# A change to a kernel

A Trainium2 kernel in Tile for eight cores. Each change is traced through the code before it is run; then its result is given, and at the end why.

## The inputs

From the reference program:

~~~python
D_MODEL = 1024
BATCH = 1
SEQ = 1024
DEPTH = 1
D_A = 2 * D_MODEL
CHUNK = 128
G_A = D_A // 128
N_HEADS_B = 8
HEAD_DIM_B = 128
D_B = N_HEADS_B * HEAD_DIM_B
PATTERNS = ((128, 1), (512, 4), (2048, 16))
N_SIDE = 64
BLK = 64
NEG = -1e30
EPS = 1e-6
SPLIT_WIDTHS = (D_A, D_A, D_A, D_B, D_B, D_B, D_B, D_MODEL, D_MODEL)
N_IN = sum(SPLIT_WIDTHS)
SPLIT_OFFS = tuple(int(o) for o in np.cumsum(SPLIT_WIDTHS)[:-1])
kernel_name = "hybrid_gmlp_dilated_attn_encoder"
_first_inputs = setup_float32
_narrow_inputs = setup_float32
_drawn_inputs = setup_float32
def setup_float32(seed: int = 0) -> dict:
    key = jax.random.key(0)
    ks = jax.random.split(key, 14)
    f32 = jnp.float32
    nrm = lambda k, shape, scale: jax.random.normal(k, shape, f32) * scale
    return {
        "x": jax.random.normal(ks[0], (BATCH, SEQ, D_MODEL), f32),
        "w_in": nrm(ks[1], (DEPTH, D_MODEL, N_IN), D_MODEL ** -0.5),
        "b_gate": nrm(ks[2], (DEPTH, 2 * D_MODEL), 0.02),
        "g_pre": 1.0 + nrm(ks[3], (DEPTH, D_MODEL), 0.02),
        "g_post": 1.0 + nrm(ks[4], (DEPTH, D_MODEL), 0.02),
        "sgu_ln_g": 1.0 + nrm(ks[5], (DEPTH, D_A), 0.02),
        "sgu_ln_b": nrm(ks[6], (DEPTH, D_A), 0.02),
        "w_spatial": nrm(ks[7], (DEPTH, G_A, CHUNK, CHUNK), CHUNK ** -0.5),
        "b_spatial": 1.0 + nrm(ks[8], (DEPTH, G_A, CHUNK), 0.1),
        "w_proj_a": nrm(ks[9], (DEPTH, D_A, D_MODEL), D_A ** -0.5),
        "w_proj_b": nrm(ks[10], (DEPTH, D_B, D_MODEL), D_B ** -0.5),
        "w_out": nrm(ks[11], (DEPTH, D_MODEL, D_MODEL), D_MODEL ** -0.5),
    }
def setup_float32(seed=0):
    import zlib
    import numpy as np
    out = dict(_first_inputs(seed))
    spreads = {}
    factors = {}
    for name, (base, spread) in spreads.items():
        noise = np.random.default_rng([zlib.crc32(name.encode()), seed]).standard_normal(out[name].shape)
        drawn = base * np.exp(spread * noise) if base else spread * noise
        out[name] = __import__('jax').numpy.asarray(drawn.astype(out[name].dtype))
    for name, factor in factors.items():
        out[name] = (out[name] * factor).astype(out[name].dtype)
    return out
def setup_float32(seed=0):
    out = dict(_narrow_inputs(seed))
    wider = {'b_gate': 11.25, 'g_post': 4.57, 'sgu_ln_g': 6.56, 'sgu_ln_b': 6.38}
    for name, times in wider.items():
        mean = out[name].mean()
        out[name] = (mean + times * (out[name] - mean)).astype(out[name].dtype)
    return out
def setup_float32(seed=0):
    import zlib
    import numpy as np
    out = dict(_drawn_inputs(seed))
    spreads = {}
    factors = {}
    for name, (base, spread) in spreads.items():
        noise = np.random.default_rng([zlib.crc32(name.encode()), seed]).standard_normal(out[name].shape)
        drawn = base * np.exp(spread * noise) if base else spread * noise
        out[name] = __import__('jax').numpy.asarray(drawn.astype(out[name].dtype))
    for name, factor in factors.items():
        out[name] = (out[name] * factor).astype(out[name].dtype)
    return out
def setup_inputs():
    return {k: jnp.asarray(v).astype(jnp.bfloat16) for k, v in setup_float32(0).items()}
~~~

## The kernel

This version passes the check below.

~~~python
import math
import numpy as np
import concourse.bass as bass
from concourse import mybir
from concourse.kernels.custom_comms.operand import DstId, remote_transfer
from concourse.libnrt import (
    PhysicalAddress,
    get_dma_mask_from_physical,
    logical_to_physical_core_id,
)
from concourse.kernels.custom_comms.mesh import (
    tile_mesh_allgather_device,
    tile_mesh_alltoall_device,
)
BF = mybir.dt.bfloat16
F32 = mybir.dt.float32
AF = mybir.ActivationFunctionType
OP = mybir.AluOpType
GROUPS = [list(range(8))]
D, S, NH = 1024, 1024, 8
DA = 2048
EPS = 1e-6
TW = 1920
ET = mybir.EngineType
def input_shard_spec():
    a8 = ("core_a", "core_b", "hbm")
    return {
        "sgu_ln_g": (None, a8),
        "sgu_ln_b": (None, a8),
        "w_spatial": (None, a8, None, None),
        "b_spatial": (None, a8, None),
    }
def bias_tables():
    z = np.arange(-1023, 1024)
    d = np.abs(z)
    cnt = (
        (d <= 64).astype(np.float64)
        + ((d % 4 == 0) & (d <= 256))
        + ((d % 16 == 0) & (d <= 1024))
    )
    out = np.empty((NH, 128, TW), np.float32)
    idx = np.arange(TW)[None, :] - 896 - np.arange(128)[:, None] + 1023
    for h in range(NH):
        slope = 2.0 ** (-8.0 * (h + 1) / NH)
        with np.errstate(divide="ignore"):
            f = np.where(cnt > 0, -slope * d + np.log(np.maximum(cnt, 1)), -1e30)
        out[h] = f.astype(np.float32)[np.clip(idx, 0, 2046)]
    return out
def rank0_route(arm):
    rank = arm.logical % 8
    dst = logical_to_physical_core_id(arm.logical - rank, arm.node_id_4, trn_type="TRN2")
    pa = PhysicalAddress.from_phys(dst)
    return rank, pa.rid, pa.pnc, get_dma_mask_from_physical(arm.pa.phys, dst)
def kernel(tc, ins, outs):
    nc = tc.nc
    V, A, P, T, SP = nc.vector, nc.scalar, nc.gpsimd, nc.tensor, nc.sync
    x = ins["x"][0]
    w_in = ins["w_in"][0]
    out = outs[0][0]
    tabs = nc.inline_tensor(bias_tables(), name="attn_bias")
    ident = nc.inline_tensor(np.eye(128, dtype=np.float32), name="ident")
    pid = nc.partition_id()
    with (
        tc.sbuf_pool(name="c", bufs=1) as c,
        tc.sbuf_pool(name="w2", bufs=2) as w2,
        tc.sbuf_pool(name="w3", bufs=3) as w3,
        tc.psum_pool(name="mm", bufs=4) as pm,
        tc.psum_pool(name="ps", bufs=2) as pss,
        tc.manual_schedule(engines={ET.PE, ET.Activation, ET.DVE}),
    ):
        A.preload_act_table_set("natural_log_exp_and_others")
        idf = c.tile([128, 128], F32, name="idf")
        A.dma_start(idf[:], ident[:, :])
        xall = c.tile([128, 8, 1024], BF, name="xall", tag="xall")
        xs = [xall[:, b, :] for b in range(8)]
        wi = w_in.rearrange("(p k) n -> p k n", p=128)
        def wload(name, off, width, **kw):
            t = c.tile([128, 4, 2, width], BF, name=name, **kw)
            SP.dma_start(t[:].rearrange("p j e n -> p (j e) n"), wi[:, :, bass.ds(pid * width + off, width)])
            return t
        def xload(b):
            SP.dma_start(xs[b], x[128 * b:128 * (b + 1), :])
        xload(0)
        g_pre = c.tile([128, 1024], BF, name="g_pre", tag="gpost")
        SP.dma_start(g_pre[:], ins["g_pre"][0:1, :].broadcast_to([128, 1024]))
        xload(1)
        w_va = wload("w_va", DA, 256)
        for b in range(2, 8):
            xload(b)
        w_u = wload("w_u", 0, 256)
        w_qk = c.tile([128, 2, 4, 2, 128], BF, name="w_qk")
        w_vz = c.tile([128, 2, 4, 2, 128], BF, name="w_vz")
        w_q, w_k, w_vb, w_zb = w_qk[:, 0], w_qk[:, 1], w_vz[:, 0], w_vz[:, 1]
        def hload(t, o):
            SP.dma_start(t.rearrange("p j e n -> p (j e) n"), wi[:, :, bass.ds(pid * 128 + 3 * DA + 1024 * o, 128)])
        hload(w_k, 1)
        hload(w_q, 0)
        hload(w_vb, 2)
        bias = c.tile([128, TW], F32, name="bias")
        SP.dma_start(bias[:], tabs[bass.ds(pid, 1), :, :].rearrange("o p x -> (o p) x"))
        w_z = wload("w_z", 2 * DA, 256)
        hload(w_zb, 3)
        ws = c.tile([128, 2, 128], BF, name="ws")
        SP.dma_start(ws[:], ins["w_spatial"][0].rearrange("g p q -> p g q"))
        bs = c.tile([1, 2, 128], BF, name="bs")
        SP.dma_start(bs[:], ins["b_spatial"][0:1, :, :])
        lng = c.tile([128, 256], BF, name="lng")
        SP.dma_start(lng[:], ins["sgu_ln_g"][0:1, :].broadcast_to([128, 256]))
        lnb = c.tile([128, 256], BF, name="lnb")
        SP.dma_start(lnb[:], ins["sgu_ln_b"][0:1, :].broadcast_to([128, 256]))
        bg = c.tile([128, 16], BF, name="bg")
        SP.dma_start(bg[:], ins["b_gate"][0].rearrange("(m p) -> p m", p=128), allow_slow_non_contiguous=True)
        w_gs, wpa, wpbs, wos = [], [], [], []
        def late(lst, name, tag, shape, src):
            t = c.tile(shape, BF, name=name, tag=tag)
            A.dma_start(t[:], src)
            lst.append(t)
        def ld_g(i):
            o = 3 * DA + 4 * 1024 + 512 * i
            late(w_gs, f"w_g{i}", f"w_g{i}", [128, 8, 512], wi[:, :, o:o + 512])
        def ld_pa(i):
            late(wpa, f"wpa{i}", f"wpa{i}", [128, 4, 1024], ins["w_proj_a"][0].rearrange("(k p) n -> p k n", p=128)[:, 4 * i:4 * i + 4, :])
        def ld_pb(i):
            late(wpbs, f"wpb{i}", ["w_va", "w_u", "w_qk", "w_z"][i], [128, 2, 1024],
                 ins["w_proj_b"][0].rearrange("(k p) n -> p k n", p=128)[:, 2 * i:2 * i + 2, :])
        def ld_o(i):
            late(wos, f"wo{i}", f"w_g{i}", [128, 4, 1024], ins["w_out"][0].rearrange("(k p) n -> p k n", p=128)[:, 4 * i:4 * i + 4, :])
        xown = c.tile([128, 1024], BF, name="xown")
        SP.dma_start(xown[:], x[bass.ds(pid * 128, 128), :])
        zero = c.tile([128, 512], BF, name="zero")
        V.memset(zero[:], 0.0)
        epsc = c.tile([128, 1], F32, name="epsc")
        V.memset(epsc[:], EPS)
        lhalf = c.tile([128, 1], F32, name="lhalf")
        V.memset(lhalf[:], math.log(0.5))
        ones = c.tile([1, 128], BF, name="ones")
        V.memset(ones[:], 1.0)
        bgh = c.tile([128, 16], F32, name="bgh")
        P.tensor_scalar(bgh[:], bg[:], 0.5, None, OP.mult)
        idb = c.tile([128, 128], BF, name="idb")
        P.tensor_copy(idb[:], idf[:])
        pw = pm.tile([128, 512], F32, name="mm")
        for i in range(11):
            T.matmul(pw[:], zero[:, 0:128], zero[:], start=True, stop=True)
        xT = c.tile([128, 4, 1024, 2], BF, name="xT")
        xTf = xT[:].rearrange("p j t e -> p j (t e)").bitcast(F32)
        vg = c.tile([128, 8, 256], BF, name="vg")
        vb = c.tile([128, 8, 128], BF, name="vb")
        st = c.tile([128, 8, 2], F32, name="st")
        junk = c.tile([128, 1024], BF, name="junk", tag="ya")
        junk2 = c.tile([128, 1024], BF, name="junk2", tag="yaT")
        ss = c.tile([128, 8], F32, name="ss")
        rr = c.tile([128, 8], F32, name="rr")
        def sumsq(b, eng):
            if eng is V:
                V.tensor_tensor_reduce(junk2[:], xs[b], xs[b], 1.0, 0.0, OP.mult, OP.add, ss[:, b:b + 1])
            else:
                A.activation(junk[:], xs[b], AF.Square, accum_out=ss[:, b:b + 1])
        def rms(lo, hi):
            A.activation(rr[:, lo:hi], ss[:, lo:hi], AF.Ln, bias=epsc[:], scale=1.0 / D)
            A.activation(rr[:, lo:hi], rr[:, lo:hi], AF.Exp, scale=-0.5)
        xn, pt = {}, {}
        def gmul(b, eng):
            xn[b] = w3.tile([128, 1024], BF, name=f"xn{b % 2}")
            eng.tensor_tensor(xn[b][:], xs[b], g_pre[:], OP.mult)
        def trans(b):
            V.tensor_scalar(xn[b][:], xn[b][:], rr[:, b:b + 1], None, OP.mult)
            pt[b] = pss.tile([128, 4, 128], F32, name="big")
            for j in range(4):
                T.transpose(pt[b][:, j, :], xn[b][:].bitcast(F32).rearrange("t (p j) -> t j p", j=4)[:, j, :], idf[:])
        def evac(b, eng):
            o = xTf[:, :, 128 * b:128 * (b + 1)]
            if eng is V:
                V.tensor_copy(o, pt[b][:])
            else:
                A.copy(o, pt[b][:])
        pvs = {}
        def v_a(b):
            if b % 2 == 0:
                pvs[b // 2] = pm.tile([128, 2, 256], F32, name="mm")
            pv = pvs[b // 2][:, b % 2, :]
            for j in range(4):
                for e in range(2):
                    T.matmul(pv, xT[:, j, 128 * b:128 * (b + 1), e], w_va[:, j, e, :],
                             start=(b % 2 == 0 and j + e == 0), stop=(j + e == 4), skip_group_check=True)
        def v_out(i):
            A.activation(vg[:, 2 * i:2 * i + 2, :], pvs[i][:], AF.Gelu_apprx_tanh)
        def v_stat(b):
            s6 = w2.tile([128, 6], F32, name="s6")
            V.bn_stats(s6[:], vg[:, b, :])
            V.bn_aggr(st[:, b, :], s6[:])
        sumsq(0, A)
        rms(0, 1)
        gmul(0, V)
        trans(0)
        evac(0, V)
        sumsq(1, A)
        rms(1, 2)
        gmul(1, V)
        gmul(3, P)
        v_a(0)
        trans(1)
        evac(1, V)
        sumsq(2, A)
        rms(2, 3)
        gmul(2, V)
        gmul(5, P)
        v_a(1)
        trans(2)
        evac(2, V)
        sumsq(3, A)
        sumsq(4, V)
        rms(3, 5)
        trans(3)
        v_a(2)
        evac(3, V)
        gmul(4, V)
        gmul(7, P)
        sumsq(5, A)
        rms(5, 6)
        trans(4)
        v_a(3)
        evac(4, V)
        trans(5)
        v_a(4)
        evac(5, V)
        gmul(6, V)
        sumsq(6, A)
        sumsq(7, A)
        rms(6, 8)
        trans(6)
        v_a(5)
        evac(6, V)
        trans(7)
        v_a(6)
        evac(7, V)
        v_a(7)
        for i in range(4):
            v_out(i)
            v_stat(2 * i)
            v_stat(2 * i + 1)
        m2 = c.tile([128, 8], F32, name="m2")
        V.tensor_tensor(m2[:], st[:, :, 0], st[:, :, 0], OP.mult)
        V.tensor_tensor(st[:, :, 1], st[:, :, 1], m2[:], OP.add)
        sta = c.tile([128, 8, 16], F32, name="sta")
        tile_mesh_allgather_device(
            tc, sta[:], st[:].rearrange("p b s -> p (b s)"), "R p f -> S p R f", replica_groups=GROUPS
        )
        xTo = c.tile([128, 4, 128, 2], BF, name="xTo")
        V.tensor_copy(
            xTo[:].rearrange("p j t e -> p j (t e)"),
            xT[:].rearrange("p j t e -> p j (t e)")[:, :, bass.ds(pid * 256, 256)],
        )
        def proj(w, m, h):
            p = pm.tile([128, 512], F32, name="mm")
            for j in range(4):
                for e in range(2):
                    T.matmul(
                        p[:], w[:, j, e, 128 * m:128 * (m + 1)], xT[:, j, 512 * h:512 * (h + 1), e],
                        start=(j + e == 0), stop=(j == 3 and e == 1),
                    )
            return p
        uz = c.tile([128, 2, 1024], BF, name="uz")
        zb = c.tile([128, 1024], BF, name="zb")
        for m in range(2):
            for h in range(2):
                p = proj(w_u, m, h)
                A.activation(uz[:, m, 512 * h:512 * (h + 1)], p[:], AF.Gelu_apprx_tanh)
                ld_g(2 * m + h)
        sum2 = c.tile([128, 16], F32, name="sum2")
        V.tensor_reduce(sum2[:], sta[:].rearrange("p r f -> p f r"), axis=mybir.AxisListType.X, op=OP.add)
        V.tensor_scalar(sum2[:], sum2[:], 0.125, None, OP.mult)
        mv = sum2[:].rearrange("p (b s) -> p b s", s=2)
        var = c.tile([128, 8], F32, name="var")
        V.tensor_tensor(var[:], mv[:, :, 0], mv[:, :, 0], OP.mult)
        V.tensor_tensor(var[:], mv[:, :, 1], var[:], OP.subtract)
        V.tensor_scalar(var[:], var[:], 0.0, EPS, OP.max, OP.add)
        A.preload_act_table_set("natural_log_exp_and_others")
        rstd = c.tile([128, 8], F32, name="rstd")
        A.activation(rstd[:], var[:], AF.Ln)
        A.activation(rstd[:], rstd[:], AF.Exp, scale=-0.5)
        for b in range(8):
            V.tensor_scalar(vg[:, b, :], vg[:, b, :], mv[:, b, 0:1], rstd[:, b:b + 1], OP.subtract, OP.mult)
        V.tensor_tensor(vg[:], vg[:], lng[:].unsqueeze(1).broadcast_to([128, 8, 256]), OP.mult)
        V.tensor_tensor(vg[:], vg[:], lnb[:].unsqueeze(1).broadcast_to([128, 8, 256]), OP.add)
        wsT = c.tile([128, 2, 128], BF, name="wsT")
        for g in range(2):
            p = pm.tile([128, 128], BF, name="mm")
            T.transpose(p[:], ws[:, g, :], idb[:])
            V.tensor_copy(wsT[:, g, :], p[:])
        qT = c.tile([128, 1024], BF, name="qT")
        kT = c.tile([128, 1024], BF, name="kT")
        for h in range(2):
            p = proj(w_k, 0, h)
            A.copy(kT[:, 512 * h:512 * (h + 1)], p[:])
            ld_pa(h)
        for h in range(2):
            p = proj(w_q, 0, h)
            A.mul(qT[:, 512 * h:512 * (h + 1)], p[:], 128 ** -0.5)
            ld_pa(2 + h)
        A.preload_act_table_set("exp_and_others")
        PT = c.tile([128, 4, 1024, 2], BF, name="PT", tag="xall")
        pns = {}
        mns, prs, ls, sbs, pss_ = {}, {}, {}, {}, {}
        def scores(b):
            ps = pss_[b] = pss.tile([128, 1024], F32, name="big")
            for h in range(2):
                T.matmul(ps[:, 512 * h:512 * (h + 1)], qT[:, 128 * b:128 * (b + 1)], kT[:, 512 * h:512 * (h + 1)])
        def smax(b):
            ps = pss_[b]
            sb = w2.tile([128, 1024], F32, name="sb")
            mx = w2.tile([128, 1], F32, name="mx")
            o = 896 - 128 * b
            V.tensor_tensor_reduce(sb[:], ps[:], bias[:, o:o + 1024], -1.0, 3e38, OP.add, OP.min, mx[:])
            pr = prs[b] = w2.tile([128, 4, 128, 2], BF, name="pr")
            ls[b] = w2.tile([128, 1], F32, name="l")
            A.activation(
                pr[:].rearrange("p j k e -> p j e k"),
                sb[:].rearrange("p (j e k) -> p j e k", j=4, e=2),
                AF.Exp, bias=mx[:], scale=-1.0, accum_out=ls[b][:],
            )
        def snorm(b):
            rl = w2.tile([128, 1], F32, name="rl")
            V.reciprocal(rl[:], ls[b][:])
            pn = pns[b] = w2.tile([128, 1024], BF, name="pn")
            V.tensor_scalar(pn[:], prs[b][:].rearrange("p j k e -> p (j k e)"), rl[:], None, OP.mult)
        def vb_half(h):
            p = pm.tile([128, 4, 128], F32, name="mm")
            for q in range(4):
                b = 4 * h + q
                for j in range(4):
                    for e in range(2):
                        T.matmul(p[:, q, :], xT[:, j, 128 * b:128 * (b + 1), e], w_vb[:, j, e, :],
                                 start=(q + j + e == 0), stop=(j == 3 and e == 1), skip_group_check=True)
            V.tensor_copy(vb[:, 4 * h:4 * h + 4, :], p[:])
        def ptrans(b):
            pt = pm.tile([128, 4, 128], F32, name="mm")
            for j in range(4):
                T.transpose(pt[:, j, :], pns[b][:].bitcast(F32)[:, 128 * j:128 * (j + 1)], idf[:])
            A.copy(
                PT[:].rearrange("p j t e -> p j (t e)").bitcast(F32)[:, :, 128 * b:128 * (b + 1)], pt[:]
            )
        def silu2(dst, p):
            th = w2.tile([128, 512], BF, name="th")
            A.activation(th[:], p[:], AF.Tanh, scale=0.5)
            V.scalar_tensor_tensor(dst, th[:], 1.0, p[:], OP.add, OP.mult)
        def z_step(m, h):
            hs = slice(512 * h, 512 * (h + 1))
            p = proj(w_z, m, h)
            zs = w2.tile([128, 512], BF, name="zs")
            silu2(zs[:], p)
            V.tensor_tensor(uz[:, m, hs], uz[:, m, hs], zs[:], OP.mult)
        def zb_step(h):
            p = proj(w_zb, 0, h)
            silu2(zb[:, 512 * h:512 * (h + 1)], p)
        gate = c.tile([128, 16, 128], BF, name="gate")
        def g_step(m4):
            p = pm.tile([128, 4, 128], F32, name="mm")
            for mm in range(4):
                for j in range(4):
                    for e in range(2):
                        T.matmul(p[:, mm, :], w_gs[m4][:, 2 * j + e, 128 * mm:128 * (mm + 1)], xTo[:, j, :, e],
                                 start=(j + e == 0), stop=(j == 3 and e == 1))
            for mm in range(4):
                m = 4 * m4 + mm
                A.activation(gate[:, m, :], p[:, mm, :], AF.Tanh, bias=bgh[:, m:m + 1], scale=0.5)
        ya = c.tile([128, 8, 2, 128], BF, name="ya")
        yaT = c.tile([128, 8, 2, 128], BF, name="yaT")
        def sgu():
            for g in range(2):
                for h in range(2):
                    p = pm.tile([128, 512], F32, name="mm")
                    T.matmul(p[:].rearrange("p (r t) -> p r t", r=4), ones[:], bs[:, g, :].unsqueeze(1).broadcast_to([1, 4, 128]), start=True, stop=False, skip_group_check=True)
                    for q in range(4):
                        b = 4 * h + q
                        T.matmul(p[:, 128 * q:128 * (q + 1)], vg[:, b, 128 * g:128 * (g + 1)], wsT[:, g, :],
                                 start=False, stop=(q == 3), skip_group_check=True)
                    V.scalar_tensor_tensor(
                        ya[:, 4 * h:4 * h + 4, g, :], p[:].rearrange("p (b t) -> p b t", b=4), 0.5,
                        uz[:, g, 512 * h:512 * (h + 1)].rearrange("p (b t) -> p b t", b=4), OP.mult, OP.mult,
                    )
            tile_mesh_alltoall_device(
                tc, yaT[:].rearrange("p r i t -> p r (i t)"), ya[:].rearrange("p r i t -> p r (i t)"), replica_groups=GROUPS
            )
        fill = [lambda: z_step(0, 0), lambda: z_step(0, 1), lambda: z_step(1, 0), lambda: z_step(1, 1),
                lambda: zb_step(0), lambda: zb_step(1), lambda: g_step(0), lambda: g_step(1)]
        vb_half(0)
        scores(0)
        scores(1)
        vb_half(1)
        smax(0)
        for b in range(8):
            snorm(b)
            if b < 7:
                smax(b + 1)
            fill[b]()
            ptrans(b)
            if b < 6:
                scores(b + 2)
            if b < 3:
                ld_pb(b)
            if b == 4:
                sgu()
        ld_pb(3)
        gpost = c.tile([128, 1024], BF, name="gpost")
        A.dma_start(gpost[:], ins["g_post"][0:1, :].broadcast_to([128, 1024]))
        g_step(2)
        yb = c.tile([128, 1024], BF, name="yb")
        for h in range(2):
            p = pm.tile([128, 512], F32, name="mm")
            for j in range(4):
                for e in range(2):
                    T.matmul(p[:], vb[:, 2 * j + e, :], PT[:, j, 512 * h:512 * (h + 1), e],
                             start=(j + e == 0), stop=(j == 3 and e == 1))
            V.scalar_tensor_tensor(yb[:, 512 * h:512 * (h + 1)], p[:], 0.5, zb[:, 512 * h:512 * (h + 1)], OP.mult, OP.mult)
        ybT = c.tile([128, 8, 128], BF, name="ybT")
        tile_mesh_alltoall_device(
            tc, ybT[:], yb[:].rearrange("p (r t) -> p r t", r=8), replica_groups=GROUPS
        )
        g_step(3)
        ld_o(0)
        ld_o(1)
        A.preload_act_table_set("natural_log_exp_and_others")
        mT = c.tile([128, 8, 128], BF, name="mT")
        ta = c.tile([128, 8, 128], F32, name="ta", tag="f4")
        psA = pss.tile([128, 8, 128], F32, name="big")
        psB = pss.tile([128, 8, 128], F32, name="big")
        for m in range(8):
            for k in range(16):
                T.matmul(psA[:, m, :], wpa[k // 4][:, k % 4, 128 * m:128 * (m + 1)], yaT[:, k // 2, k % 2, :], start=(k == 0), stop=(k == 15))
            if m % 4 == 3:
                q = slice(m - 3, m + 1)
                V.scalar_tensor_tensor(ta[:, q, :], gate[:, q, :], 1.0, psA[:, q, :], OP.add, OP.mult)
        for m in range(8):
            for k in range(8):
                T.matmul(psB[:, m, :], wpbs[k // 2][:, k % 2, 128 * m:128 * (m + 1)], ybT[:, k, :], start=(k == 0), stop=(k == 7))
            if m % 4 == 3:
                q = slice(m - 3, m + 1)
                tb = w2.tile([128, 4, 128], F32, name="tb", tag="sb")
                V.scalar_tensor_tensor(tb[:], gate[:, 8 + m - 3:8 + m + 1, :], 1.0, psB[:, q, :], OP.add, OP.mult)
                V.tensor_tensor(mT[:, q, :], ta[:, q, :], tb[:], OP.add)
        po = [pm.tile([128, 512], F32, name="mm") for h in range(2)]
        junk3 = c.tile([128, 1024], BF, name="junk3", tag="ya")
        s2 = c.tile([128, 2], F32, name="s2")
        yg = c.tile([128, 1024], F32, name="yg", tag="f4")
        for h in range(2):
            hs = slice(512 * h, 512 * (h + 1))
            for k in range(8):
                T.matmul(po[h][:], mT[:, k, :], wos[k // 4][:, k % 4, hs], start=(k == 0), stop=(k == 7))
            A.activation(junk3[:, hs], po[h][:], AF.Square, accum_out=s2[:, h:h + 1])
            V.tensor_tensor(yg[:, hs], po[h][:], gpost[:, hs], OP.mult)
        sq = c.tile([128, 1], F32, name="sq")
        V.tensor_tensor(sq[:], s2[:, 0:1], s2[:, 1:2], OP.add)
        A.activation(sq[:], sq[:], AF.Ln, bias=epsc[:], scale=0.25 / D)
        A.activation(sq[:], sq[:], AF.Exp, bias=lhalf[:], scale=-0.5)
        fin = c.tile([128, 1024], BF, name="fin")
        allo = c.tile([128, 8, 1024], BF, name="allo", tag="xall")
        for h in range(2):
            hs = slice(512 * h, 512 * (h + 1))
            V.scalar_tensor_tensor(fin[:, hs], yg[:, hs], sq[:], xown[:, hs], OP.mult, OP.add)
        with tc.collective(replica_groups=GROUPS, shared_outs=[allo[:]], sems=2) as cc:
            for arm in tc.SwitchCoreId([ET.Pool], n=256):
                rank, rid, pnc, mask = rank0_route(arm)
                if rank == 0:
                    cc.wait_entry_barrier(synchronizes=[allo[:]])
                    total = sum(
                        bin(get_dma_mask_from_physical(
                            logical_to_physical_core_id(arm.logical + r, arm.node_id_4, trn_type="TRN2"), arm.pa.phys
                        )).count("1")
                        for r in range(1, 8)
                    )
                    for h in range(2):
                        cc.wait_inc(cc.sems[h], total, acquire=[allo[:, 1:, 512 * h:512 * (h + 1)]])
                else:
                    for h in range(2):
                        hs = slice(512 * h, 512 * (h + 1))
                        cc.remote_dma_fused([
                            remote_transfer(
                                dst_ids=[DstId(rid=rid, pnc=pnc)], dma_engine_mask=mask, remote_sem=cc.sems[h].sem,
                                src=fin[:, hs], dst=allo[:, rank, hs],
                            )
                        ])
        SP.dma_start(out[0:128, :], fin[:])
        with tc.If(pid == 0):
            for h in range(2):
                hs = slice(512 * h, 512 * (h + 1))
                SP.dma_start(out.rearrange("(r p) f -> p r f", p=128)[:, 1:, hs], allo[:, 1:, hs])
~~~

## The check

Each version is built for the chip and then run in the instruction-level simulator with its race detector on. The run must end, and the outputs must be finite and agree with the reference within bounds. A version can fail by a data race, a semaphore race, a deadlock, NaN or inf, wrong values, a read of memory that it has not written, or a refusal by the build. The simulator fills memory that was never written with NaN and refuses most reads of bytes that still belong to an earlier tile. Tile gives a tile its slot at its first write; tiles of one tag take their slots in the order in which the code first writes them, while other ready work may be reordered; a deadlock over slots is found when the kernel is built.

## Change 1, to the kernel above

~~~diff
--- before.py
+++ after.py
@@ -148,20 +148,15 @@
         vb = c.tile([128, 8, 128], BF, name="vb")
         st = c.tile([128, 8, 2], F32, name="st")
         junk = c.tile([128, 1024], BF, name="junk", tag="ya")
-        junk2 = c.tile([128, 1024], BF, name="junk2", tag="yaT")
         ss = c.tile([128, 8], F32, name="ss")
         rr = c.tile([128, 8], F32, name="rr")
-        def sumsq(b, eng):
-            if eng is V:
-                V.tensor_tensor_reduce(junk2[:], xs[b], xs[b], 1.0, 0.0, OP.mult, OP.add, ss[:, b:b + 1])
-            else:
-                A.activation(junk[:], xs[b], AF.Square, accum_out=ss[:, b:b + 1])
-        def rms(lo, hi):
-            A.activation(rr[:, lo:hi], ss[:, lo:hi], AF.Ln, bias=epsc[:], scale=1.0 / D)
-            A.activation(rr[:, lo:hi], rr[:, lo:hi], AF.Exp, scale=-0.5)
+        def rms(b):
+            A.activation(junk[:], xs[b], AF.Square, accum_out=ss[:, b:b + 1])
+            A.activation(rr[:, b:b + 1], ss[:, b:b + 1], AF.Ln, bias=epsc[:], scale=1.0 / D)
+            A.activation(rr[:, b:b + 1], rr[:, b:b + 1], AF.Exp, scale=-0.5)
         xn, pt = {}, {}
         def gmul(b, eng):
-            xn[b] = w3.tile([128, 1024], BF, name=f"xn{b % 2}")
+            xn[b] = w3.tile([128, 1024], BF, name="xnp" if eng is P else "xnv")
             eng.tensor_tensor(xn[b][:], xs[b], g_pre[:], OP.mult)
         def trans(b):
             V.tensor_scalar(xn[b][:], xn[b][:], rr[:, b:b + 1], None, OP.mult)
@@ -189,51 +184,23 @@
             s6 = w2.tile([128, 6], F32, name="s6")
             V.bn_stats(s6[:], vg[:, b, :])
             V.bn_aggr(st[:, b, :], s6[:])
-        sumsq(0, A)
-        rms(0, 1)
+        for b in range(8):
+            rms(b)
+        for b in (3, 5, 7):
+            gmul(b, P)
         gmul(0, V)
         trans(0)
         evac(0, V)
-        sumsq(1, A)
-        rms(1, 2)
-        gmul(1, V)
-        gmul(3, P)
         v_a(0)
-        trans(1)
-        evac(1, V)
-        sumsq(2, A)
-        rms(2, 3)
-        gmul(2, V)
-        gmul(5, P)
-        v_a(1)
-        trans(2)
-        evac(2, V)
-        sumsq(3, A)
-        sumsq(4, V)
-        rms(3, 5)
-        trans(3)
-        v_a(2)
-        evac(3, V)
-        gmul(4, V)
-        gmul(7, P)
-        sumsq(5, A)
-        rms(5, 6)
-        trans(4)
-        v_a(3)
-        evac(4, V)
-        trans(5)
-        v_a(4)
-        evac(5, V)
-        gmul(6, V)
-        sumsq(6, A)
-        sumsq(7, A)
-        rms(6, 8)
-        trans(6)
-        v_a(5)
-        evac(6, V)
-        trans(7)
-        v_a(6)
-        evac(7, V)
+        for b in range(1, 8):
+            if b % 2 == 0 or b == 1:
+                gmul(b, V)
+            trans(b)
+            evac(b, V)
+            if b >= 3:
+                v_a(b - 1)
+            if b < 2:
+                v_a(b)
         v_a(7)
         for i in range(4):
             v_out(i)
@@ -340,19 +307,21 @@
             A.copy(
                 PT[:].rearrange("p j t e -> p j (t e)").bitcast(F32)[:, :, 128 * b:128 * (b + 1)], pt[:]
             )
-        def silu2(dst, p):
-            th = w2.tile([128, 512], BF, name="th")
-            A.activation(th[:], p[:], AF.Tanh, scale=0.5)
-            V.scalar_tensor_tensor(dst, th[:], 1.0, p[:], OP.add, OP.mult)
         def z_step(m, h):
             hs = slice(512 * h, 512 * (h + 1))
             p = proj(w_z, m, h)
-            zs = w2.tile([128, 512], BF, name="zs")
-            silu2(zs[:], p)
-            V.tensor_tensor(uz[:, m, hs], uz[:, m, hs], zs[:], OP.mult)
+            th = w2.tile([128, 512], BF, name="th")
+            A.activation(th[:], p[:], AF.Tanh, scale=0.5)
+            def rest():
+                zs = w2.tile([128, 512], BF, name="zs")
+                V.scalar_tensor_tensor(zs[:], th[:], 1.0, p[:], OP.add, OP.mult)
+                V.tensor_tensor(uz[:, m, hs], uz[:, m, hs], zs[:], OP.mult)
+            return rest
         def zb_step(h):
             p = proj(w_zb, 0, h)
-            silu2(zb[:, 512 * h:512 * (h + 1)], p)
+            th = w2.tile([128, 512], BF, name="th")
+            A.activation(th[:], p[:], AF.Tanh, scale=0.5)
+            return lambda: V.scalar_tensor_tensor(zb[:, 512 * h:512 * (h + 1)], th[:], 1.0, p[:], OP.add, OP.mult)
         gate = c.tile([128, 16, 128], BF, name="gate")
         def g_step(m4):
             p = pm.tile([128, 4, 128], F32, name="mm")
@@ -389,17 +358,22 @@
         scores(1)
         vb_half(1)
         smax(0)
+        snorm(0)
+        rest = None
         for b in range(8):
-            snorm(b)
             if b < 7:
                 smax(b + 1)
-            fill[b]()
+            if rest:
+                rest()
+            if b < 7:
+                snorm(b + 1)
             ptrans(b)
+            rest = fill[b]()
             if b < 6:
                 scores(b + 2)
             if b < 3:
                 ld_pb(b)
-            if b == 4:
+            if b == 5:
                 sgu()
         ld_pb(3)
         gpost = c.tile([128, 1024], BF, name="gpost")
@@ -423,30 +397,34 @@
         A.preload_act_table_set("natural_log_exp_and_others")
         mT = c.tile([128, 8, 128], BF, name="mT")
         ta = c.tile([128, 8, 128], F32, name="ta", tag="f4")
-        psA = pss.tile([128, 8, 128], F32, name="big")
-        psB = pss.tile([128, 8, 128], F32, name="big")
-        for m in range(8):
-            for k in range(16):
-                T.matmul(psA[:, m, :], wpa[k // 4][:, k % 4, 128 * m:128 * (m + 1)], yaT[:, k // 2, k % 2, :], start=(k == 0), stop=(k == 15))
-            if m % 4 == 3:
-                q = slice(m - 3, m + 1)
-                V.scalar_tensor_tensor(ta[:, q, :], gate[:, q, :], 1.0, psA[:, q, :], OP.add, OP.mult)
-        for m in range(8):
-            for k in range(8):
-                T.matmul(psB[:, m, :], wpbs[k // 2][:, k % 2, 128 * m:128 * (m + 1)], ybT[:, k, :], start=(k == 0), stop=(k == 7))
-            if m % 4 == 3:
-                q = slice(m - 3, m + 1)
-                tb = w2.tile([128, 4, 128], F32, name="tb", tag="sb")
-                V.scalar_tensor_tensor(tb[:], gate[:, 8 + m - 3:8 + m + 1, :], 1.0, psB[:, q, :], OP.add, OP.mult)
-                V.tensor_tensor(mT[:, q, :], ta[:, q, :], tb[:], OP.add)
-        po = [pm.tile([128, 512], F32, name="mm") for h in range(2)]
+        for h in range(2):
+            q = slice(4 * h, 4 * h + 4)
+            psA = pm.tile([128, 4, 128], F32, name="mm")
+            for m in range(4):
+                o = 128 * (4 * h + m)
+                for k in range(16):
+                    T.matmul(psA[:, m, :], wpa[k // 4][:, k % 4, o:o + 128], yaT[:, k // 2, k % 2, :], start=(k == 0), stop=(k == 15))
+            V.scalar_tensor_tensor(ta[:, q, :], gate[:, q, :], 1.0, psA[:], OP.add, OP.mult)
+        for h in range(2):
+            q = slice(4 * h, 4 * h + 4)
+            psB = pm.tile([128, 4, 128], F32, name="mm")
+            for m in range(4):
+                o = 128 * (4 * h + m)
+                for k in range(8):
+                    T.matmul(psB[:, m, :], wpbs[k // 2][:, k % 2, o:o + 128], ybT[:, k, :], start=(k == 0), stop=(k == 7))
+            tb = w2.tile([128, 4, 128], F32, name="tb", tag="sb")
+            V.scalar_tensor_tensor(tb[:], gate[:, 8 + 4 * h:12 + 4 * h, :], 1.0, psB[:], OP.add, OP.mult)
+            V.tensor_tensor(mT[:, q, :], ta[:, q, :], tb[:], OP.add)
+        po = [pss.tile([128, 512], F32, name="big") for h in range(2)]
         junk3 = c.tile([128, 1024], BF, name="junk3", tag="ya")
         s2 = c.tile([128, 2], F32, name="s2")
         yg = c.tile([128, 1024], F32, name="yg", tag="f4")
+        for kk in range(2):
+            for h in range(2):
+                for k in range(4 * kk, 4 * kk + 4):
+                    T.matmul(po[h][:], mT[:, k, :], wos[k // 4][:, k % 4, 512 * h:512 * (h + 1)], start=(k == 0), stop=(k == 7))
         for h in range(2):
             hs = slice(512 * h, 512 * (h + 1))
-            for k in range(8):
-                T.matmul(po[h][:], mT[:, k, :], wos[k // 4][:, k % 4, hs], start=(k == 0), stop=(k == 7))
             A.activation(junk3[:, hs], po[h][:], AF.Square, accum_out=s2[:, h:h + 1])
             V.tensor_tensor(yg[:, hs], po[h][:], gpost[:, hs], OP.mult)
         sq = c.tile([128, 1], F32, name="sq")
~~~

### Trace

1. Hunks, in order.
- (a) `junk2` (tag "yaT") goes. `rms(b)` now does Square, Ln and Exp on one column of `ss` and `rr`. `xn` tags become "xnp" and "xnv" (3 slots each).
- (b) Prologue: all eight `rms` first, three Pool `gmul`s, then a loop of `gmul`/`trans`/`evac`/`v_a`. Touches `rr`, `xT`, "big", "mm".
- (c) `silu2` goes. `z_step` and `zb_step` return a closure holding `p` ("mm") and `th`.
- (d) Attention loop: `snorm` one trip earlier, `ptrans` before `fill`, the closure run in the next trip, `sgu()` at b == 5.
- (e) `psA`/`psB` become four one-bank "mm" tiles. `po` moves to "big". The output matmuls are split by `kk`.

2. Hunk (a), statistics. Is every column that is read written? `rms(0)` to `rms(7)` each write `ss[:, b:b+1]` through `accum_out`, then `rr[:, b:b+1]`. `trans(b)` reads `rr[:, b:b + 1]` only. The removed `sumsq(4, V)` is replaced by the Square for b = 4. No name of the removed helpers remains in the printed calls. Ln, Exp and Square follow the same preload as before. With `junk2` gone, tag "yaT" has the single tile `yaT` of 8*2*128*2 = 4096 bytes, already the maximum of that tag, so space does not grow.

3. Do the xn slots hold up? "xnp" gets xn 3, 5, 7: three tiles, three slots, no waiting. "xnv" gets 0, 1, 2, 4, 6. The fourth (xn4) needs xn0, last read by the transposes of `trans(0)`. `evac(0, V)` already waited for those, and it precedes `gmul(4, V)` on Vector. xn6 needs xn1, likewise finished. The condition `b % 2 == 0 or b == 1` covers 1, 2, 4, 6; with 0 outside and 3, 5, 7 on Pool, all eight exist before their `trans`. Vector multiplies xn3 in place after Pool wrote it; Tile tracks that dependency.

4. Prologue loop by hand. b=1: gmul, trans, evac, `v_a(1)`. b=2: trans and evac only. b=3: `v_a(2)`. b=7: `v_a(6)`; then `v_a(7)` outside. Each `v_a(b)` follows `evac(b)`. `pvs` is created at 0, 2, 4, 6 in order, and pvs[3] can take the slot of `pw`, which has no reader. For odd b, no matmul has start: the even group's start cleared the bank's bits, and its writes set bits only on its own 256 columns. As the Trainium skill says of PSUM, writes to the clear columns then overwrite, so both halves are right. "big": `trans(2)` needs pt[0], read by `evac(0)`. Activation does not wait on this chain, so nothing turns back on itself.

5. Loop (d), first trip. Before it: scores 0 and 1, `smax(0)`, `snorm(0)`. Trip 0: `smax(1)`, no rest, `snorm(1)`, `ptrans(0)`, `z_step(0,0)`, `scores(2)`. `scores(2)` needs the "big" slot of ps0, read by `smax(0)`: earlier on Vector. `pn` 1 takes the second slot. Closures capture their own `p` and `th` as function locals.

6. Middle trip, b=3. `smax(4)` needs sb2, read by the Exp of 2, and pr2, read by `snorm(2)`; both earlier. `rest()` for z_step(1,0) waits for its Tanh, issued on Activation in trip 2. `snorm(4)` needs the `pn` slot of pn2, read by `ptrans(2)` in trip 2: earlier on PE. `ptrans(3)` reads pn3 from trip 2. `fill[3]` takes `th`, two slots, the older already read by a rest. No wait points to something later in its own queue.

7. Last trips. Trip 6 runs zb's second rest, `snorm(7)`, `ptrans(6)` and `g_step(0)`, which returns None. Trip 7 skips smax, rest and snorm, runs `ptrans(7)` and `g_step(1)`. No rest is lost: the closures of fills 0 to 5 run in trips 1 to 6, so `zb` is complete before `yb` reads it.

8. `sgu()` at b == 5. Is `uz` complete? The rest of `z_step(1,1)` (fill[3]) ran in trip 4, so yes. But the closure of `fill[5]`, `zb_step(1)`, is pending, holding one of four "mm" slots until trip 6. `sgu` writes four "mm" tiles, t1 to t4. Three slots are left. Does t4 have to wait for the pending `p`? If slots were handed out strictly by rotation, t4 would get the held slot, whose reader stands on Vector after t4's own `V.scalar_tensor_tensor`: a cycle.

9. Follow that under allocation from a pool of free slots, which is how Tile's scheduler works. t1's only reader is the Vector op of (g=0,h=0), whose predecessors are `smax(6)`, the rest of fill[4] and `snorm(6)`, none depending on t4. It frees t1's slot; t4 takes it. Under free-slot allocation the cycle does not form. The printed code itself does not show the rule, so some risk stays here.

10. The other effects of moving `sgu`: PE order is `zb_step(1)`, `scores(7)`, sgu. Later, `smax(7)` on Vector waits on scores 7, earlier on PE. `ya` replaces `junk`, long finished, and `yaT` is read only in the tail.

11. Hunk (e). Each `psA` is [128, 4, 128] fp32 = 2048 bytes, one bank. The four column groups run one after another, each with k == 0 start; start clears bits and not data, so finished columns stay. Columns `o = 128 * (4 * h + m)` give 0..384 and 512..896. `gate[:, 8 + 4 * h:12 + 4 * h, :]` is 8..11 and 12..15, as before. Two psA and two psB fit the four "mm" slots as earlier tiles are drained in order. `tb` is 2 KiB in the 4 KiB "sb" slot. Each Vector op has at most one PSUM input.

12. `po`: two "big" tiles, each in a slot sized 4 KiB, so h=0 and h=1 lie in different banks. Order: po0 k 0-3, po1 k 0-3, po0 k 4-7, po1 k 4-7. Two groups are open at once, but the Trainium skill's zero region covers only the output's own bank, so po1's start leaves po0's bits alone. mT 0-3 comes from q of h=0 and the rest from h=1, so every operand is written. The "big" slots of ps6 and ps7 were read by `smax`. `yg` replaces `ta` in "f4" after the last `mT` add, earlier on Vector.

13. Weighing: the index maps, accumulation flags and slot chains close. The riskiest access is t4 of `sgu` while zb's `p` is pending; t1's `V.scalar_tensor_tensor` into `ya` frees a slot ahead of it. The forecast is a pass, with a slot deadlock at the build as the main alternative.

Verdict before the run: it passes the check (chance of passing: 77 in 100).

### Result

The version passed the check.

## Why change 1 passed

A near version deadlocked:

~~~text
concourse.bass_interp.DeadlockException: Deadlock detected!
Tile xn1_237 (needed by I-238, InstTensorTensor from kernel.py::160) is waiting for a slot of tag 'xn1' (without tag= or offset=, a tile's tag is its name) of pool 'w3' (bufs=3); all of that tag's slots are held by xn1_213, xn1_215, xn1_217.
If the tiles on a line above must be live at the same time, raise bufs= for their tag or give some of them another tag.
Core 0, ins I-239, InstTensorScalarPtr from kernel.py::162 deadlocked waiting for instruction I-238, InstTensorTensor from kernel.py::160 to complete in instruction I-239
[cut]
~~~

From that version to this one:

~~~diff
--- before.py
+++ after.py
@@ -157,5 +157,5 @@
         xn, pt = {}, {}
         def gmul(b, eng):
-            xn[b] = w3.tile([128, 1024], BF, name=f"xn{b % 2}")
+            xn[b] = w3.tile([128, 1024], BF, name="xnp" if eng is P else "xnv")
             eng.tensor_tensor(xn[b][:], xs[b], g_pre[:], OP.mult)
         def trans(b):
~~~

The near version broke on the slots of pool `w3`, which has bufs=3. Change 1 writes xn 3, 5 and 7 in `for b in (3, 5, 7): gmul(b, P)`, before `gmul(1, V)`.

Under the near version's `name=f"xn{b % 2}"`, these three fill every slot of tag 'xn1'. Its message says so: xn1_237, needed by I-238, waits while xn1_213, xn1_215 and xn1_217 hold all of them. In the printed code these are xn 1 against xn 3, 5 and 7: only odd b take that tag, and 3, 5 and 7 are written before 1. A slot frees only after `trans(3)`, which comes after `gmul(1, V)` and `trans(1)` in the code's order on Vector, so the wait closes a cycle; I-239, the scaling in `trans(1)` two lines below the multiply, waits on I-238.

The line `name="xnp" if eng is P else "xnv"` prevents it. "xnp" has three tiles for three slots. "xnv" takes 0, 1, 2, 4, 6, and the fourth waits only for xn 0, whose reads end before `evac(0, V)` completes.

The parity tag also stands in the earlier passing kernel. There `gmul(1, V)` comes before `gmul(3, P)`, and xn 7, the fourth, needs only xn 1, already transposed.

The deciding rule, slots by tag in the code's order of first writes, is stated with the check; the message shows it at work.

The trace in hindsight. Step 3 decided it: it counted three tiles on three slots for "xnp" and traced xn 4 back to xn 0 and xn 6 back to xn 1. Step 4 has one false detail: at b=2 the loop does not run "trans and evac only", because `b % 2 == 0` also runs `gmul(2, V)`, as step 3 had counted; the outcome does not turn on it. Step 9 rested on free-slot allocation for the fourth "mm" tile of `sgu`, and said that the printed code does not show the rule. The pass settles that no slot deadlock arises there in this build. Nothing here was run on a chip.

To carry over. When a change hoists some tile writes ahead of others, recount each tag's slots in the new order of first writes, and check that a tile past `bufs` waits only for one whose last reader comes earlier.
